# A change to a kernel

A Trainium2 kernel in Tile. Each change is traced through the code before it is run; then its result is given, and at the end why.

## The inputs

From the reference program:

~~~python
D_MODEL = 1024
BATCH = 1
SEQ = 512
DEPTH = 2
DEC_BATCH = 1
DEC_SEQ = 32
PAST_LEN = 512
CHUNK = 64
N_EVEN = (DEPTH + 1) // 2
N_ODD = DEPTH // 2
MIX_WIDTH = D_MODEL
SB_WIDTH = MIX_WIDTH // 2
SB_HEAD_DIM = 64
N_SB_HEADS = SB_WIDTH // SB_HEAD_DIM
SB_SCALE = SB_HEAD_DIM ** -0.5
Q_BLOCK = 128
D_RNN = MIX_WIDTH // 2
N_LRU_BLOCKS = 8
LRU_BLOCK = D_RNN // N_LRU_BLOCKS
CONV_W = 4
LRU_C = 8.0
IN_WIDTH = 3 * SB_WIDTH + 2 * D_RNN
POOL_WINDOWS = (2, 4, 8, 16)
N_POOL_GROUPS = len(POOL_WINDOWS)
POOL_GROUP = D_MODEL // N_POOL_GROUPS
POOL_BUF = max(POOL_WINDOWS) - 1
D_FF = -(-8 * D_MODEL // (3 * 256)) * 256
EPS = 1e-6
kernel_name = "stickbreak_rglru_pool_streaming_step"
_drawn_inputs = setup_inputs
def setup_inputs(seed: int = 0) -> dict:
    key = jax.random.key(seed)
    ks = jax.random.split(key, 32)
    def nrm(k, shape, scale=1.0):
        return jax.random.normal(k, shape, jnp.float32) * scale
    a0 = jax.random.uniform(ks[14], (N_EVEN, D_RNN), jnp.float32, minval=0.9, maxval=0.999) ** (1.0 / LRU_C)
    return {
        "x_prompt": nrm(ks[0], (BATCH, SEQ, D_MODEL)),
        "x_sample": nrm(ks[1], (DEC_BATCH, DEC_SEQ, D_MODEL)),
        "cache_sb_k": nrm(ks[2], (N_EVEN, DEC_BATCH, PAST_LEN, N_SB_HEADS, SB_HEAD_DIM)),
        "cache_sb_v": nrm(ks[3], (N_EVEN, DEC_BATCH, PAST_LEN, N_SB_HEADS, SB_HEAD_DIM)),
        "state_lru_h": nrm(ks[4], (N_EVEN, DEC_BATCH, D_RNN), 0.5),
        "state_lru_conv": nrm(ks[5], (N_EVEN, DEC_BATCH, CONV_W - 1, D_RNN)),
        "state_pool": nrm(ks[6], (N_ODD, DEC_BATCH, POOL_BUF, D_MODEL)),
        "hyb_w_in": nrm(ks[7], (N_EVEN, D_MODEL, IN_WIDTH), D_MODEL ** -0.5),
        "hyb_conv_w": nrm(ks[8], (N_EVEN, CONV_W, D_RNN), CONV_W ** -0.5),
        "hyb_conv_b": nrm(ks[9], (N_EVEN, D_RNN), 0.01),
        "hyb_rg_w": nrm(ks[10], (N_EVEN, N_LRU_BLOCKS, LRU_BLOCK, LRU_BLOCK), LRU_BLOCK ** -0.5),
        "hyb_rg_b": nrm(ks[11], (N_EVEN, D_RNN), 0.01),
        "hyb_ig_w": nrm(ks[12], (N_EVEN, N_LRU_BLOCKS, LRU_BLOCK, LRU_BLOCK), LRU_BLOCK ** -0.5),
        "hyb_ig_b": nrm(ks[13], (N_EVEN, D_RNN), 0.01),
        "hyb_lambda": jnp.log(a0) - jnp.log1p(-a0),
        "hyb_w_out": nrm(ks[15], (N_EVEN, MIX_WIDTH, D_MODEL), MIX_WIDTH ** -0.5),
        "pool_w": nrm(ks[16], (N_ODD, N_POOL_GROUPS, POOL_GROUP, POOL_GROUP), POOL_GROUP ** -0.5),
        "pool_scale": 1.0 + nrm(ks[17], (N_ODD, D_MODEL), 0.1),
        "norm_mix": 1.0 + nrm(ks[18], (DEPTH, D_MODEL), 0.1),
        "norm_ffn": 1.0 + nrm(ks[19], (DEPTH, D_MODEL), 0.1),
        "ffn_gate": nrm(ks[20], (DEPTH, D_MODEL, D_FF), D_MODEL ** -0.5),
        "ffn_up": nrm(ks[21], (DEPTH, D_MODEL, D_FF), D_MODEL ** -0.5),
        "ffn_down": nrm(ks[22], (DEPTH, D_FF, D_MODEL), D_FF ** -0.5),
        "norm_final": 1.0 + nrm(ks[23], (D_MODEL,), 0.1),
    }
def setup_inputs(seed=0):
    import zlib
    import numpy as np
    out = dict(_drawn_inputs(seed))
    spreads = {}
    factors = {'hyb_rg_b': 8.0, 'hyb_ig_b': 8.0}
    for name, (base, spread) in spreads.items():
        noise = np.random.default_rng([zlib.crc32(name.encode()), seed]).standard_normal(out[name].shape)
        drawn = base * np.exp(spread * noise) if base else spread * noise
        out[name] = __import__('jax').numpy.asarray(drawn.astype(out[name].dtype))
    for name, factor in factors.items():
        out[name] = (out[name] * factor).astype(out[name].dtype)
    return out
~~~

## The kernel

This version passes the check below. Parts that the changes do not touch are left out, as marked.

~~~python
import math
from contextlib import ExitStack
import concourse.bass as bass
import concourse.tile as tile
from concourse import mybir
from concourse.masks import make_identity
from concourse._compat import with_exitstack
F32 = mybir.dt.float32
F32R = mybir.dt.float32r
AF = mybir.ActivationFunctionType
ALU = mybir.AluOpType
P = 128
NS, NP = 32, 512
T = NS + NP
HN = T // 2
HALVES = ((0, slice(0, HN)), (1, slice(HN, T)))
LAST = (slice(0, NS + 256), slice(NS + 256, T))
D = 1024
KD = D // P
# ... lines 20 to 33 left out
):
    nc = tc.nc
    ve, ac, gp, pe = nc.vector, nc.scalar, nc.gpsimd, nc.tensor
    cst = ctx.enter_context(tc.tile_pool(name="cst", bufs=1))
    big = ctx.enter_context(tc.tile_pool(name="big", bufs=1))
    s2 = ctx.enter_context(tc.tile_pool(name="s2", bufs=2))
# ... lines 40 to 55 left out
    def small(t="sm"):
        return psm.tile([P, 512], F32, tag=t, name=nm(t))
# ... lines 58 to 85 left out
    gvec = cst.tile([KD, P], F32, name="gvec")
# ... lines 87 to 95 left out
    for r0, n, src in (
# ... lines 97 to 107 left out
    ):
        gp.dma_start(vec[r0 : r0 + n], src)
# ... lines 110 to 113 left out
                         compare_op=ALU.is_gt, fill=0.0, base=0, channel_multiplier=1)
    mone = cst.tile([P, NS], F32, name="mone")
    gp.tensor_scalar(mone, m01, -1.0, 1.0, op0=ALU.mult, op1=ALU.add)
    cols0 = cst.tile([P, KD], F32, name="cols0")
    pc = small()
    pe.transpose(pc[:, :KD], gvec, ident[:KD, :KD])
    ve.tensor_copy(cols0, pc[:, :KD])
    cols = cst.tile([P, 96], F32, name="cols")
    col = lambda i: cols[:, i : i + 1] if i >= KD else cols0[:, i : i + 1]
    def load_w(src, nk):
        raw = wp.tile([P, 8, P], F32, tag="raw", name=nm("raw"))
        nc.sync.dma_start(raw[:, :nk], src.rearrange("(k p) m -> p k m", p=P))
        hi = wp.tile([P, 8, P], F32R, tag="whi", name=nm("whi"))
        ac.activation(hi[:, :nk], raw[:, :nk], AF.Copy)
        lo = wp.tile([P, 8, P], F32R, tag="wlo", name=nm("wlo"))
        ve.tensor_tensor(lo[:, :nk], raw[:, :nk], hi[:, :nk].bitcast(F32), op=ALU.subtract)
        return hi, lo
    def mm3(ps, w, wi, xh, xl, first, last, parts):
        wh, wl = w
        seq = [(wh, xh), (wh, xl), (wl, xh)]
        for j, (a, b) in enumerate(seq):
            for h, s in parts:
                pe.matmul(ps[:, h, : s.stop - s.start], lhsT=a[:, wi, :], rhs=b[:, s],
                          start=first and j == 0, stop=last and j == 2)
    def gemm_steps(ps, src, xh, xl, order=None, parts=HALVES):
        n = src.shape[0] // P
        step = 8 if n == 8 else n // 2
        w = [None]
        def one(pos, j, i):
            if j == 0:
                w[0] = load_w(src[pos * P : (pos + step) * P, :], step)
            mm3(ps, w[0], i, xh[pos + i], xl[pos + i], pos + j == 0, pos + j == n - 1, parts)
        return [lambda a=(pos, j, i): one(*a)
                for pos in range(0, n, step) for j, i in enumerate(order or range(step))]
    def gemm(*a, **k):
        for f in gemm_steps(*a, **k):
            f()
    x = big.tile([P, KD, T], F32, name="x")
    def finish_rs(ss, parts):
        rt = s2.tile([P, 8], F32, tag="rt", name=nm("rt"), bufs=1)
        for r, c0, c1 in parts:
            act(rt[r, c0:c1], ss[r, c0:c1], AF.Sqrt, bias=eps[r], scale=1.0 / D)
            ve.reciprocal(rt[r, c0:c1], rt[r, c0:c1])
        return rt
    def spread(r, rt, ts, bank):
        pb = bank(), bank()
        for t, s in enumerate(ts):
            n = s.stop - s.start
            o = pb[0][:, P * t : P * t + n] if t < 4 else pb[1][:, :n]
            pe.transpose(o, rt[:n, t : t + 1].to_broadcast([n, P]), ident[:n, :n])
        ac.activation(r[:, ts[0].start : ts[3].stop], pb[0], AF.Copy)
        ac.activation(r[:, ts[4]], pb[1][:, : ts[4].stop - ts[4].start], AF.Copy)
    class Norm:
        def __init__(self, gcol):
            self.gcol, self.bank = gcol, small
            self.xh, self.xl = [], []
            self.acc = s2.tile([P, T + NS], F32, tag="nacc", name=nm("nacc"), bufs=1)[:, :T]
        def square(self, k):
            if k == 0:
                ac.activation(self.acc, x[:, k], AF.Square)
            else:
                t = s2.tile([P, T + NS], F32, tag="nsq", name=nm("nsq"), bufs=1)[:, :T]
                ac.activation(t, x[:, k], AF.Square)
                ve.tensor_add(self.acc, self.acc, t)
        def tiles(self, k):
            return [lp.tile([P, T], F32R, tag=f"x{p}{k}", name=nm("x" + p)) for p in "hl"]
        def split(self, k, f=None):
            g = col(self.gcol + k)
            h, l = self.tiles(k)
            (f or ac.activation)(h, x[:, k], AF.Copy, scale=g)
            ve.scalar_tensor_tensor(l, x[:, k], g, h.bitcast(F32), op0=ALU.mult, op1=ALU.subtract)
            self.xh.append(h)
            self.xl.append(l)
        def add(self, k):
            self.split(k)
            self.square(k)
        def rs_tok(self, parts):
            phase("sqrt_and_others")
            pr = self.bank()
            sl = []
            for r0, c, a in parts:
                o = (slice(r0, r0 + a.shape[1]), c, c + 1)
                pe.matmul(pr[o[0], c : c + 1], lhsT=a, rhs=ones[:, 0:1], start=True, stop=True)
                sl.append(o)
            return finish_rs(pr, [(slice(0, P), 0, 4)] + sl[4:])
        def rs(self):
            r = self.r = s2.tile([P, T], F32, tag="rs", name=nm("rs"), bufs=1)
            ts = [slice(P * t, min(T, P * (t + 1))) for t in range(5)]
            rt = self.rs_tok([(0, t, self.acc[:, s]) for t, s in enumerate(ts)])
            return lambda: spread(r, rt, ts, self.bank)
    class Norm2(Norm):
        def tiles(self, k):
            b = fb(k, "xs")
            return rr(b[:, :T]), rr(b[:, T:])
    class Forms(Norm):
        names = ("b11", "n1", "n2", "b21", "t3", "t4", "b22")
        def __init__(self, gcol, t0):
            super().__init__(gcol)
            self.f, self.d, self.t0 = {}, {}, t0
        def tmp(self, i):
            b = hp.tile([P, T], F32, tag=f"h{'hl'[i % 2]}{self.t0 + i // 2}", name=nm("tmp"))
            return b[:, :HN], b[:, HN:]
        def form(self, n):
            if n not in self.f:
                i = 2 * self.names.index(n)
                if i == 12:
                    b = fb(12, n)
                    b = b[:, :1088], b[:, 1088:]
                else:
                    b = fb(i, n), fb(i + 1, n)
                self.f[n] = [rr(t).rearrange("p (k c) -> p k c", k=4) for t in b]
            return self.f[n]
        def put(self, n, j, src, scale=None):
            h, l = [t[:, j] for t in self.form(n)]
            if scale is None:
                ac.activation(h, src, AF.Copy)
                ve.tensor_tensor(l, src, h.bitcast(F32), op=ALU.subtract)
            else:
                ac.activation(h, src, AF.Copy, scale=scale)
                ve.scalar_tensor_tensor(l, src, scale, h.bitcast(F32), op0=ALU.mult, op1=ALU.subtract)
        def add(self, k):
            j, g = k % 4, col(self.gcol + k)
            x0, x1 = x[:, k, :HN], x[:, k, HN:]
            if k < 4:
# ... lines 238 to 240 left out
                self.put("b11", j, x0, g)
                ve.tensor_tensor(d, x0, x1, op=ALU.subtract)
                self.put("n1", j, d, g)
            else:
                d, g0 = self.d[j], col(self.gcol + j)
# ... lines 246 to 248 left out
                self.put("n2", j, q, -1.0)
                self.put("b21", j, x0, g)
                ve.scalar_tensor_tensor(r, x[:, j, HN:], g0, t, op0=ALU.mult, op1=ALU.subtract)
                self.put("t3", j, r, -1.0)
                ve.scalar_tensor_tensor(q, x0, g, q, op0=ALU.mult, op1=ALU.subtract)
                self.put("t4", j, q, -1.0)
                self.put("b22", j, t)
            self.square(k)
    class LateForms(Forms):
        def block(self, k, h):
            j = k % 4
            if k >= 4 or not h:
                return [t[:, j] for t in self.form("b21" if k >= 4 and not h else "b22" if h else "b11")]
            if ("b12", j - j % 2) not in self.f:
                self.f["b12", j - j % 2] = [rr(t) for t in self.tmp2(4 + j // 2)]
            return [t[:, HN * (j % 2) : HN * (j % 2 + 1)] for t in self.f["b12", j - j % 2]]
        def tmp2(self, i):
            return [hp.tile([P, T], F32R if i > 3 else F32, tag=f"h{p}{i}", name=nm("tmp")) for p in "hl"]
        def add(self, k, at):
            gk, (j, i) = col(self.gcol + k), (k % 4, k % 4 // 2)
            bs = [(x[:, k, s], *self.block(k, h)) for h, s in HALVES]
            for src, h, _ in bs:
                ac.activation(h, src, AF.Copy, scale=gk)
            sq = self.acc if k == 0 else hp.tile([P, T], F32, tag=f"h{'hl'[k % 2]}0", name=nm("nsq"))
            ac.activation(sq, x[:, k], AF.Square)
            def low():
                for src, h, l in bs:
                    ve.scalar_tensor_tensor(l, src, gk, h.bitcast(F32), op0=ALU.mult, op1=ALU.subtract)
# ... lines 277 to 282 left out
            at(1, low)
            if k < 4:
                h, l = [b[:, j] for b in self.form("n1")]
                at(1, lambda: ve.tensor_tensor(d, x[:, k, :HN], x[:, k, HN:], op=ALU.subtract))
                at(2, lambda: ac.activation(h, d, AF.Copy, scale=gk))
                at(3, lambda: ve.scalar_tensor_tensor(l, d, gk, h.bitcast(F32), op0=ALU.mult, op1=ALU.subtract))
            else:
                at(1, lambda: ac.activation(t, x[:, k, HN:], AF.Copy, scale=gk))
        def sum(self, n, i, at):
            g = lambda k: col(self.gcol + k)
            d, t, q = [b[i] for b in (self.d, self.t, self.q)]
            o = d if n == "t3" else q
            h, l = [b[:, 2 * i : 2 * i + 2] for b in self.form(n)]
            def value():
                for j in range(2):
                    k = 2 * i + j
                    if n == "n2":
                        ve.scalar_tensor_tensor(q[:, j], d[:, j], g(k), t[:, j], op0=ALU.mult, op1=ALU.add)
                    elif n == "t3":
                        ve.scalar_tensor_tensor(d[:, j], x[:, k, HN:], g(k), t[:, j], op0=ALU.mult, op1=ALU.subtract)
                    else:
                        ve.scalar_tensor_tensor(q[:, j], x[:, 4 + k, :HN], g(4 + k), q[:, j], op0=ALU.mult, op1=ALU.subtract)
            at(0, value)
            at(1, lambda: ac.activation(h, o, AF.Copy, scale=-1.0))
            at(2, lambda: ve.scalar_tensor_tensor(l, o, -1.0, h.bitcast(F32), op0=ALU.mult, op1=ALU.subtract))
# ... lines 308 to 311 left out
    for t in range(4):
        for h in range(2):
            px = small(("sm", "z")[h])
# ... lines 315 to 317 left out
    pxs = small()
    for k in range(KD):
        pe.transpose(pxs[:, NS * k : NS * (k + 1)], xsin[:NS, P * k : P * (k + 1)], ident[:NS, :NS])
    ve.tensor_copy(x[:, :, 0:NS], pxs[:, : NS * KD].rearrange("p (k s) -> p k s", k=KD))
    for k in range(KD):
        n0.split(k, act)
    pc = small()
    pe.transpose(pc[:, :96], vec, ident[:96, :96])
    ve.tensor_copy(cols, pc[:, :96])
    junk = scr("sB")
    ss = cst.tile([P, 8], F32, name="ss")
    for t in range(4):
        ac.activation(junk, xin[t], AF.Square, accum_out=ss[:, t : t + 1])
    ac.activation(junk[:NS], xsin[:NS], AF.Square, accum_out=ss[:NS, 4:5])
    phase("sqrt_and_others")
    rt = finish_rs(ss, [(slice(0, P), 0, 4), (slice(0, NS), 4, 5)])
    rs = s2.tile([P, T], F32, tag="rs", name="rs0", bufs=1)
    spread(rs, rt, [slice(NS + P * t, NS + P * (t + 1)) for t in range(4)] + [slice(0, NS)], small)
    rsv = half(rs)
    kcs = [lp.tile([P, 512], F32, tag=f"kc{i}", name=nm("kc")) for i in range(2)]
    bdr, bdi = [t.rearrange("p (c o) -> p c o", c=4) for t in kcs]
    for t, src in ((bdr, rg_w), (bdi, ig_w)):
        gp.memset(t, 0.0)
        wv = src[0].rearrange("(c two) i o -> two i c o", two=2)
        gp.dma_start(t[0:64, :, 0:64], wv[0])
        gp.dma_start(t[64:128, :, 64:128], wv[1])
    sp = cst.tile([P, 4], F32, name="sp")
# ... lines 345 to 351 left out
    ve.tensor_scalar(ly, lq_, 2.0, None, op0=ALU.add)
# ... lines 353 to 361 left out
    ve.scalar_tensor_tensor(sp, lq_, 2.0, ly2, op0=ALU.mult, op1=ALU.add)
# ... lines 363 to 365 left out
    ve.tensor_scalar(sp2, sp, 2.0, None, op0=ALU.mult)
# ... lines 367 to 370 left out
    for c in range(4):
        ps = accp()
        gemm(ps, W0[:, 1536 + P * c : 1536 + P * (c + 1)], n0.xh, n0.xl)
# ... lines 374 to 376 left out
        ve.tensor_mul(U[:, 3:35], ps[:, 0, 0:NS], rs[:, 0:NS])
        ve.tensor_mul(U[:, 38 : 38 + HN - NS], ps[:, 0, NS:HN], rs[:, NS:HN])
        ve.tensor_mul(U[:, 38 + HN - NS : 550], ps[:, 1, :HN], rs[:, HN:])
# ... lines 380 to 388 left out
        for bd, dst, gi in ((bdr, tr, 0), (bdi, ti, 4)):
            for s, e in ((0, 274), (274, LT)):
                pg = small("z" if s else "sm")
# ... lines 392 to 411 left out
    def states_out():
        pst = small()
# ... lines 414 to 437 left out
    mh = [hp.tile([P, T], F32R, tag=f"hh{p}", name=nm("mh")) for p in range(4)]
    ml = [hp.tile([P, T], F32R, tag=f"hl{p}", name=nm("ml")) for p in range(4)]
# ... lines 440 to 445 left out
        ve.tensor_tensor_scan(r, r, r, 1.0, op0=ALU.mult, op1=ALU.min)
# ... lines 447 to 509 left out
    parts = {}
# ... lines 511 to 516 left out
        parts[name, p] = h, l
# ... lines 518 to 535 left out
    def steps(src, xh, xl, out, **k):
        ps = []
        def first(f):
            ps.append(accp())
            fs.extend(gemm_steps(ps[0], src, xh, xl, **k))
        fs = []
        def go(j):
            if j == 0:
                first(None)
            fs[j]()
            if j == KD - 1:
                out(ps[0])
        return [lambda j=j: go(j) for j in range(KD)]
# ... lines 549 to 552 left out
    def sample_z(r):
        s = slice(64 * r, 64 * r + 64)
        zp, zq = small("z"), small("z")
        for p in range(4):
            o = slice(32 * p, 32 * p + 32)
# ... lines 558 to 568 left out
    def sample_t(r, new):
        z = wts["s", r]
        pw = small()
# ... lines 572 to 580 left out
    def sample_o(r):
        wt, wn = wts["s", r, 0], wts["s", r, 1]
        po = small()
# ... lines 584 to 588 left out
        for p in range(4):
            o = slice(32 * p, 32 * p + 32)
            ve.tensor_copy(at[o, 64 * r : 64 * r + 64], po[o, 64 * p : 64 * p + 64])
    def sample_out():
        pt = small()
        pe.transpose(pt[:, :P], at, ident)
        for p in range(4):
            ac.activation(mh[p][:, 0:NS], pt[:, NS * p : NS * (p + 1)], AF.Copy)
        for p in range(4):
            ve.tensor_tensor(ml[p][:, 0:NS], pt[:, NS * p : NS * (p + 1)], mh[p][:, 0:NS].bitcast(F32), op=ALU.subtract)
    def gate(c):
        def out(ps):
            g = hp.tile([P, T], F32, tag=f"hh{4 + c}", name=nm("G"))
            ve.tensor_mul(half(g), ps[:, :, :HN], rsv)
            t = s2.tile([P, T], F32, tag=("nacc", "nsq")[c % 2], name=nm("gt"), bufs=1)
            ac.activation(t, g, AF.Square, scale=0.044715 ** 0.5)
            ve.scalar_tensor_tensor(t, t, 1.0, g, op0=ALU.add, op1=ALU.mult)
            act(t, t, AF.Tanh, scale=(2.0 / math.pi) ** 0.5)
            ve.scalar_tensor_tensor(t, t, 1.0, g, op0=ALU.add, op1=ALU.mult)
            ve.scalar_tensor_tensor(t, t, 0.5, H[c], op0=ALU.mult, op1=ALU.mult)
            h = hp.tile([P, T], F32R, tag=f"hh{4 + c}", name=nm("mh"))
            l = hp.tile([P, T], F32R, tag=f"hl{4 + c}", name=nm("ml"))
            ac.activation(h, t, AF.Copy)
            ve.tensor_tensor(l, t, h.bitcast(F32), op=ALU.subtract)
            mh.append(h)
            ml.append(l)
        return steps(W0[:, 2048 + P * c : 2048 + P * (c + 1)], n0.xh, n0.xl, out)
    def add_x(ps, m):
        ve.tensor_add(half(x[:, m]), half(x[:, m]), ps[:, :, :HN])
    n1 = []
    def mix_out(m):
        def out(ps):
            add_x(ps, m)
            if m > 1:
                n1[0].add(m)
        return steps(w_out[0][:, P * m : P * (m + 1)], mh, ml, out, order=(4, 5, 6, 0, 1, 2, 7, 3))
    main = [f for p in range(4) for f in qkv(p)] + [f for c in range(4) for f in gate(c)]
    main += [f for pair in zip(mix_out(0), mix_out(1)) for f in pair]
    small_ones = [(4 + 2 * p, cached_k, p) for p in range(4)] + [(20, states_out)]
    us = []
    for p in range(4):
        at_k, at_v = 24 * p + 15 + 3, 24 * p + 23 + 3
        small_ones += [(at_k, k_tok, p), (at_k + 2, k_smp, p), (at_v, v_tok, p), (at_v + 3, v_smp, p)]
        us += [(at_k + 1 + 5 * i, at_v + 2, (unit_z, unit_t, unit_o), (p, i)) for i in range(4)]
    us += [(110 + 6 * r, 0, (sample_z, sample_t, sample_o), (r,)) for r in range(2)]
# ... lines 634 to 640 left out
    with tc.manual_schedule(engines={mybir.EngineType.PE}):
        for n, f in enumerate(main):
# ... lines 643 to 658 left out
    def give(*ts):
        for t in ts:
# ... lines 661 to 663 left out
    class Steps:
# ... lines 665 to 668 left out
        def tick(self, sup=None):
# ... lines 670 to 674 left out
            if sup:
                sup.ahead()
# ... lines 677 to 680 left out
    class Supply:
        def __init__(self, l, plain=False):
            self.l, self.raw, self.w, self.start = l, {}, {}, None
            self.ops = []
            for fp in range(PAIRS):
                self.base = 22 * fp - (6 if plain else 8) * bool(fp)
                (self.pair if fp or not plain else self.plain)(fp)
# ... lines 688 to 690 left out
        def due(self, fp):
            k = (fp - 1) // 2
            fs = [f for f in (4 * k - 2, 4 * k - 1, 4 * k + 1, 4 * k) if f >= 0]
            return fs if fp else [], (0, 1) if fp == PAIRS else (1 - fp % 2,)
        def rows(self, fp, at):
            fs, hs = self.due(fp)
            for (t0, t1), (f, h) in zip(at, [(f, h) for h in hs for f in fs[::2]]):
# ... lines 698 to 700 left out
                self.split(t1, (f // 2, h), (f // 2, h))
        def row(self, f, h):
            return [t.rearrange("p (i c) -> p i c", i=2)[:, f % 2] for t in self.need((f // 2, h))]
        def op(self, at, cost, f):
            self.ops.append((self.base + at, cost, f))
        def load(self, at, n, f):
            def go():
                self.raw[n] = slot(f"r{n[0]}")
                f(self.raw[n])
            self.op(at, 1, go)
        def split(self, at, n, *drop):
            def go():
                hi, lo, raw = slot(f"h{n[0]}", F32R), slot(f"l{n[0]}", F32R), self.raw[n]
                ac.activation(hi, raw, AF.Copy)
                ve.tensor_tensor(lo, raw, hi.bitcast(F32), op=ALU.subtract)
                self.w[n] = hi, lo
                give(*[self.raw.pop(d) for d in drop])
            self.op(at, 2, go)
        def blocks(self, at, n, *which):
            def go(t):
                for b, (f, kh) in enumerate(which):
                    for u, src in enumerate((ffn_gate, ffn_up)):
                        w = src[self.l][512 * kh : 512 * (kh + 1), P * f : P * (f + 1)].rearrange("(k p) m -> p k m", p=P)
# ... lines 724 to 728 left out
        def add(self, at, n, a, b, *drop):
            def go():
                t = self.raw[n] = slot(f"r{n[0]}")
                ve.tensor_add(t, self.raw[a], self.raw[b])
                give(*[self.raw.pop(d) for d in drop])
            self.op(at, 1, go)
        def pair(self, fp):
            n = lambda s: (s, fp)
            f0, f1 = 2 * fp, 2 * fp + 1
            self.blocks(-19, n("t1"), (f1, 0), (f1, 1))
            self.blocks(-17, n("a11"), (f0, 0))
            self.split(-11, n("a11"))
            self.split(-9, n("t1"))
            self.add(-8, n("t2"), n("t1"), n("a11"), n("t1"), n("a11"))
            self.blocks(-6, n("t3"), (f1, 0), (f0, 0))
            self.rows(fp, ((-4, 2), (-3, 3)))
            self.split(0, n("t2"))
            self.blocks(0, n("a12"), (f0, 1))
            self.blocks(2, n("a22"), (f1, 1))
            self.split(4, n("t3"), n("t3"))
            self.split(6, n("a12"))
            self.add(7, n("t4"), n("t2"), n("a12"), n("t2"), n("a12"))
            self.split(8, n("a22"), n("a22"))
            self.split(10, n("t4"), n("t4"))
        def plain(self, fp):
            for j, (t0, t1) in enumerate(((-20, -12), (-18, -10), (-9, -5), (-8, -4))):
                n = f"a{j // 2 + 1}{j % 2 + 1}", fp
                self.blocks(t0, n, (2 * fp + j // 2, j % 2))
                self.split(t1, n, n)
        def ahead(self):
            if self.start is None:
# ... lines 760 to 762 left out
        def need(self, n):
            while n not in self.w:
                self.ops.pop(0)[2]()
            return self.w[n]
        def done(self, n):
            give(*self.w.pop(n))
    supply = Supply(0)
    supply.need(("t1", 0))
    n1.append(Forms(16, 8))
    n1[0].add(0)
    n1[0].add(1)
    ORDER = (("a11", "b11"), ("t1", "n1"), ("t2", "n2"), ("t3", "t3"), ("a12", "b21"), ("a22", "t4"), ("t4", "b22"))
    def block_product(sup, nin, fp, i, u, o, first):
        a, b = ORDER[i]
        (wh, wl), (bh, bl) = [v(w) for w in sup.need((a, fp))], nin.form(b)
        mms = [m for k in range(4) for m in ((wh[:, u, k], bh[:, k]), (wh[:, u, k], bl[:, k]))]
        mms += [(wl[:, u, k], bh[:, k]) for k in range(4)]
        for n, (lt, r) in enumerate(mms):
            pe.matmul(o, lhsT=lt, rhs=r, start=first and n == 0, stop=n == 11, skip_group_check=True)
    early = {}
    with tc.manual_schedule(engines={mybir.EngineType.PE}):
        for m in range(2, KD):
            if m == KD - 1:
                for i, u in ((0, 0), (0, 1), (1, 0)):
                    early[i, u] = small("z" if i else "sm")[:, :HN]
                    block_product(supply, n1[0], 0, i, u, early[i, u], True)
            for f in mix_out(m):
                f()
    for guard in (wg, hg, pguard):
        guard.__exit__(None, None, None)
    hp = ctx.enter_context(tc.tile_pool(name="hp2", bufs=1, side="right", reuse_waits="tile"))
    sc = ctx.enter_context(tc.tile_pool(name="sc2", bufs=2, side="right", reuse_waits="tile"))
    sl2 = ctx.enter_context(tc.tile_pool(name="sl2", bufs=1, side="right", reuse_waits="tile"))
    spare += range(6, 17)
    pone = ctx.enter_context(tc.tile_pool(name="pone", bufs=4, space=bass.MemoryType.PSUM, reuse_waits="tile"))
    n1[0].bank = lambda: one("sc")
    def one(n):
        return pone.tile([P, 512], F32, tag="one", name=nm(n))
    def hidden(n, t, f, hid):
        a, b = [hp.tile([P, T], F32R, tag=f"h{p}{f % 6}", name=nm("h" + p)) for p in "hl"]
        def low():
            ve.tensor_tensor(b, t, a.bitcast(F32), op=ALU.subtract)
            hid[f] = a, b
        beat.later(n, lambda: ac.activation(a, t, AF.Copy))
        beat.later(n + 1, low)
    def plain(sup, nin, hid):
        s, out = [sc.tile([P, 2 * T], F32, tag=t, bufs=1, name=nm(t)).rearrange("p (f c) -> p f c", f=2) for t in "su"]
        acc = {}
        def mm(i, us, k, bank=None):
            for u in us:
                n = f"a{i + 1}{k // 4 + 1}", 0
                wh, wl = [v(w)[:, u, k % 4] for w in sup.need(n)]
                for h in range(2):
                    if k == 0:
                        acc[i, u, h] = bank()[:, :HN]
                    bh, bl = nin.block(k, h)
                    for j, (a, b) in enumerate(((wh, bh), (wh, bl), (wl, bh))):
                        pe.matmul(acc[i, u, h], lhsT=a, rhs=b, start=k == 0 and j == 0, stop=k == KD - 1 and j == 2,
                                  skip_group_check=True)
            if k % 4 == 3 and us[-1]:
                sup.done(n)
        def gate_out(i):
            for h, c in HALVES:
                ve.tensor_mul(s[:, i, c], acc[i, 0, h], nin.r[:, c])
            beat.later(1, lambda: act(s[:, i], s[:, i], AF.Silu))
            beat.later(2, lambda: ve.tensor_mul(s[:, i], s[:, i], nin.r))
        def up_out(i):
            for h, c in HALVES:
                ve.tensor_mul(out[:, i, c], acc[i, 1, h], s[:, i, c])
            hidden(1, out[:, i], i, hid)
        return mm, gate_out, up_out
    def strassen(sup, nin, fp, hid, early):
        st = {}
        def product(i, u):
            if i == 0 and u == 0:
                st["s"], st["u"] = [sc.tile([P, 2 * T], F32, tag=t, bufs=1, name=nm(t)).rearrange("p (f c) -> p f c", f=2) for t in "su"]
            if i == 0:
                st["abc", u] = [sc.tile([P, HN], F32, tag=t, name=nm(t)) for t in "abc"]
            bank = "XZXXYXZ"[i]
            first = i in (0, 1, 4)
            if first:
                st[bank, u] = early.get((i, u)) or (small("z") if bank == "Z" else one("xy"))[:, :HN]
            o = st[bank, u]
            sup.need((ORDER[i][0], fp))
            beat.tick(sup)
            if (i, u) not in early:
                block_product(sup, nin, fp, i, u, o, first)
            if u:
                sup.done((ORDER[i][0], fp))
            pa, pb, pc = st["abc", u]
            s, out = st["s"], st["u" if u else "s"]
            h0, h1 = slice(0, HN), slice(HN, T)
            def gate(j):
                ve.tensor_mul(s[:, j, h1], s[:, j, h1], nin.r[:, h1])
                beat.later(1, lambda: act(s[:, j], s[:, j], AF.Silu))
                beat.later(2 if j else 1, lambda: ve.tensor_mul(s[:, j], s[:, j], nin.r))
            if i == 0:
                ac.activation(pa, o, AF.Copy)
            elif i == 2:
                ac.activation(pb, o, AF.Copy)
            elif i == 3:
                ac.activation(pc, o, AF.Copy)
                Z = st["Z", u]
                beat.later(1, lambda: ve.scalar_tensor_tensor(out[:, 1, h1], Z, -1.0, pc, op0=ALU.mult, op1=ALU.subtract))
            elif i == 4:
                ve.tensor_tensor(out[:, 0, h0], o, pa, op=ALU.add)
                if not u:
                    beat.later(1, lambda: ve.tensor_mul(s[:, 0, h0], s[:, 0, h0], nin.r[:, h0]))
            elif i == 5 and u == 0:
                ve.scalar_tensor_tensor(s[:, 1, h0], o, -1.0, nin.r[:, h0], op0=ALU.mult, op1=ALU.mult)
                gate(1)
            elif i == 5:
# ... lines 875 to 878 left out
                hidden(2, out[:, 1], 2 * fp + 1, hid)
            elif i == 6 and u == 0:
                ve.tensor_tensor(s[:, 0, h1], o, pb, op=ALU.add)
                gate(0)
            elif i == 6:
                ve.tensor_tensor(out[:, 0, h1], o, pb, op=ALU.add)
                beat.later(1, lambda: ve.tensor_mul(out[:, 0], out[:, 0], s[:, 0]))
                hidden(1, out[:, 0], 2 * fp, hid)
        return [lambda i=i, u=u: product(i, u) for i in range(7) for u in range(2)]
    def ffn(sup, nin, after=None, mid={}, last=None, first=None):
        hid = {} if first is None else first
        def down(fp):
            fs, hs = sup.due(fp)
            def bank(m, hf, s):
                beat.tick(sup)
                while any(f not in hid for f in fs):
                    beat.tick(sup)
                c = slice(P * (m % 4), P * (m % 4 + 1))
                ps = small()[:, :HN]
                for i, f in enumerate(fs):
                    (wh, wl), (a, b) = sup.row(f, m // 4), hid[f]
                    for j, (lt, r) in enumerate(((wh, a), (wh, b), (wl, a))):
                        pe.matmul(ps, lhsT=lt[:, c], rhs=r[:, s], start=i == 0 and j == 0,
                                  stop=i == len(fs) - 1 and j == 2)
                xs = x[:, m, s]
                ve.tensor_add(xs, xs, ps)
                if hf and m % 4 == 3:
                    for f in fs[::2]:
                        sup.done((f // 2, m // 4))
            return [lambda a=(m, hf, s): bank(*a) for h in hs for m in range(4 * h, 4 * h + 4) for hf, s in HALVES] if fs else []
        def last_down():
            fs, _ = sup.due(PAIRS)
            groups = [(0, 1)] + [(m,) for m in range(2, KD)]
            for ms in groups:
                ps = {(m, h): one("ps")[:, :HN] for m in ms for h in range(2)}
                for i, f in enumerate(fs):
                    for (m, h), o in ps.items():
                        (wh, wl), (a, b) = sup.row(f, m // 4), hid[f]
                        c, s = slice(P * (m % 4), P * (m % 4 + 1)), HALVES[h][1]
                        for j, (lt, r) in enumerate(((wh, a), (wh, b), (wl, a))):
                            pe.matmul(o, lhsT=lt[:, c], rhs=r[:, s], start=i == 0 and j == 0,
                                      stop=i == len(fs) - 1 and j == 2, skip_group_check=True)
                    if i % 2 or len(ms) > 1:
                        beat.tick(sup)
                for (m, h), o in ps.items():
                    xs = x[:, m, HALVES[h][1]]
                    ve.tensor_add(xs, xs, o)
                for m in ms:
                    beat.later(1, lambda m=m: after(m))
            beat.flush()
            for h in range(2):
                for f in fs[::2]:
                    sup.done((f // 2, h))
        for fp in range(PAIRS):
            if fp or first is None:
                prods, sums = strassen(sup, nin, fp, hid, {} if fp or first is not None else early), down(fp)
                for n, f in enumerate(prods):
                    if (fp, n) in mid:
                        mid[fp, n]()
                    f()
                    few = len(sup.due(fp)[0]) < 4
                    for _ in range(n > 3 if few else 0 if n < 5 else 3 if n == 5 else 1):
                        if sums:
                            sums.pop(0)()
        if last:
# ... lines 944 to 947 left out
        return hid
    BW = HN - NS - P
    NL = 512 - P - 3 * BW
    TS = [(NS, P)] + [(NS + P - 15 + BW * t, P) for t in range(3)] + [(T - NL - 15, NL + 15), (0, NS)]
    bm = hp.tile([P, 4 * BW], F32, name="bm").rearrange("p (g c) -> p g c", g=4)
    bf = hp.tile([P, 512], F32, name="bf").rearrange("p (g c) -> p g c", g=4)
    bl = big.tile([P, 512], F32, tag="ko", name="bl")[:, : 4 * (NL + NS)].rearrange("p (g c) -> p g c", g=4)
    def band(o, win, off):
        n = o.shape[1]
        gp.affine_select(o, o, pattern=[[1, n]], compare_op=ALU.is_ge, fill=0.0, base=off, channel_multiplier=-1)
        gp.affine_select(o, o, pattern=[[-1, n]], compare_op=ALU.is_ge, fill=0.0, base=win - 1 - off, channel_multiplier=1)
    eye = big.tile([P, P], F32, name="eye")[:, :BW]
    eyl = cst.tile([P, NL], F32, name="eyl")[: NL + 15]
    def bands(*gs):
        if 0 in gs:
            gp.memset(eye, 1.0)
            band(eye, 1, 15)
            gp.memset(eyl, 1.0)
            band(eyl, 1, 15)
        for g in gs:
            win = WINDOWS[g]
            gp.memset(bf[:, g], 1.0 / win)
            gp.memset(bm[:, g], 1.0 / win)
            for c in range(win - 1):
                gp.memset(bf[:, g, c : c + 1], 1.0 / (c + 1))
            band(bf[:, g], win, 0)
            band(bm[:, g], win, 15)
            gp.tensor_sub(bf[:, g], bf[:, g], ident)
            gp.tensor_sub(bm[:, g], bm[:, g], eye)
            sa = bl[0:NS, g, NL:]
            gp.memset(sa, 1.0 / win)
            band(sa, win, 0)
            gp.tensor_sub(sa, sa, ident[:NS, :NS])
            ha = bl[32:47, g, NL:]
            gp.memset(ha, 1.0 / win)
            band(ha, win, 15)
            la = bl[: NL + 15, g, :NL]
            gp.memset(la, 1.0 / win)
            band(la, win, 15)
            gp.tensor_sub(la, la, eyl)
# ... lines 988 to 995 left out
    hist = big.tile([P, P], F32, tag="at", name="hist")[:, :120].rearrange("p (k t) -> p k t", k=KD)
    ptb = []
    def pool_hist(i):
        pw, hraw = pool["w"], pool["hraw"]
        if not i:
            ph = small()
            pe.transpose(ph[:, :120], hraw[:120, :P], ident[:120, :120])
            ve.tensor_copy(hist, ph[:, :120].rearrange("p (t k) -> p k t", k=KD))
# ... lines 1004 to 1007 left out
        phh = small()
# ... lines 1009 to 1013 left out
    n2 = []
    def after0(m, *_):
        if m == 0:
            n2.append(Norm2(8))
            pool["h"] = rr(fb(12, "pwh")[:, :2048])
            pool["lb"] = fb(10, "pwl"), fb(11, "pwl")
        n2[0].add(m)
        if m >= 4:
            g = m - 4
            pw = pool["w"]
            h = pool["h"][:, 512 * g : 512 * (g + 1)]
            ac.activation(h, pw[g], AF.Copy)
            pwl.append(rr(pool["lb"][g // 2][:, 512 * (g % 2) : 512 * (g % 2 + 1)]))
            ve.tensor_tensor(pwl[g], pw[g], h.bitcast(F32), op=ALU.subtract)
    def scales(n):
        n.out = n.rs()
        phase("silu_and_others")
    ET = mybir.EngineType
    queues = {ET.PE, ET.DVE, ET.Activation, ET.SP}
    with tc.manual_schedule(engines=queues):
        ffn(supply, n1[0], after0, {(0, 3): lambda: scales(n1[0]), (0, 7): lambda: n1[0].out(), **{(2 * g + 2, 4): lambda g=g: bands(g) for g in range(4)},
                                    (PAIRS - 1, 7): pool_load,
                                    (PAIRS - 1, 12): lambda: pool_hist(0)}, lambda: [pool_hist(i) for i in (1, 2)])
    n2 = n2[0]
    pwh = pool["h"]
    pts = [ptb[0][:, 512 * i : 512 * (i + 1)] for i in range(2)]
    na30 = cst.tile([P, 30], F32, name="na30")
    pst = cst.tile([P, KD, 30], F32, name="pst")
    for o, c0 in ((0, NS - 15), (15, T - 15)):
        ve.tensor_copy(na30[:, o : o + 15], n2.acc[:, c0 : c0 + 15])
        gp.tensor_mul(pst[:, :, o : o + 15], x[:, :, c0 : c0 + 15],
                      cols[:, 8:16].unsqueeze(2).to_broadcast([P, KD, 15]))
    a2 = n2.acc
    ptm = [slot("ptm") for t in range(5)]
    def pool_in(pi, t, i):
        c, n = TS[t]
        for k in range(4 * i, 4 * i + 4):
            o = pi[:n, 256 * (k // 2 % 2) : 256 * (k // 2 % 2 + 1)]
            hi, lo = pwh[:, 256 * k : 256 * (k + 1)], pwl[k // 2][:, 256 * (k % 2) : 256 * (k % 2 + 1)]
            for j, (l, r) in enumerate(((n2.xh[k], hi), (n2.xl[k], hi), (n2.xh[k], lo))):
                pe.matmul(o, lhsT=l[:, c : c + n], rhs=r, start=k % 2 == 0 and j == 0, stop=k % 2 == 1 and j == 2)
    def pool_mid(pi, t, i, eng):
        n = TS[t][1]
        o = (pts[i] if t == 5 else ptm[t][:, 512 * i : 512 * (i + 1)])[:n]
        if eng:
            ve.tensor_scalar(o, pi[:n], rt[:n, t : t + 1], None, op0=ALU.mult)
        else:
            ac.activation(o, pi[:n], AF.Copy, scale=rt[:n, t : t + 1])
    def pool_state(hf):
        pq = one("pq")
# ... lines 1064 to 1066 left out
        ac.activation(so[:30], pq[:30], AF.Copy, scale=rt[:30, 6:7])
# ... lines 1068 to 1071 left out
    def after(n, f):
        todo.setdefault(step[0] + n, []).append(f)
    def due():
        step[0] += 1
        for f in todo.pop(step[0], []):
            f()
    step = [0]
    def pool_out(m):
        g, i = m // 2, m // 4
        c = slice(P * m, P * (m + 1))
        ci = slice(P * (m % 4), P * (m % 4 + 1))
        pa, pb = small("z"), small()
        for o, l, r in (
            (pa[:, NS : NS + P], ptm[0][:, c], bf[:, g]),
            (pa[:, NS + P : HN], ptm[1][:, c], bm[:, g]),
            (pb[:, :BW], ptm[2][:, c], bm[:, g]),
            (pb[:, BW : 2 * BW], ptm[3][:, c], bm[:, g]),
            (pa[:, :NS], pts[i][:47, ci], bl[:47, g, NL:]),
            (pb[:, 2 * BW : HN], ptm[4][: NL + 15, c], bl[: NL + 15, g, :NL]),
        ):
            pe.matmul(o, lhsT=l, rhs=r, start=True, stop=True)
        for h, pp in enumerate((pa, pb)):
            xs = x[:, m, h * HN : (h + 1) * HN]
            ve.scalar_tensor_tensor(xs, pp[:, :HN], col(40 + m), xs, op0=ALU.mult, op1=ALU.add)
        due()
        n3.add(m, after)
    with tc.manual_schedule(engines=queues):
        supply = Supply(1, plain=True)
        for _ in range(2):
            supply.ops.pop(0)[2]()
        banks = {}
        def into(t, i):
            banks[t, i] = (small if t == 0 and not i else lambda: small("z") if t < 3 and not i else one("pi"))()
            pool_in(banks[t, i], t, i)
        def mid(*ts):
            for n, (t, i) in enumerate(ts):
                pool_mid(banks[t, i], t, i, n % 2)
        supply.need(("a12", 0))
        for _ in range(2):
            supply.ops.pop(0)[2]()
        for t in range(6):
            into(t, 0)
        rt = n2.rs_tok([(0, j, a2[:, c : c + n]) for j, (c, n) in enumerate(TS)] + [(0, 6, na30)])
# ... lines 1115 to 1121 left out
        for m in range(KD):
# ... lines 1123 to 1128 left out
            else:
                if m == 3:
                    mid((5, 1))
                    first = {}
# ... lines 1133 to 1185 left out
        def out(t):
            s, dst = TT[t]
            n = s.stop - s.start
            y = slot("y")
            q = fss[:n, 3 * t : 3 * t + 3]
            for h in range(2):
                ac.activation(y[:n, 512 * h : 512 * (h + 1)], fin[t][h][:n], AF.Square, accum_out=q[:, h : h + 1])
            ve.tensor_add(q[:, 2:3], q[:, 0:1], q[:, 1:2])
            act(q[:, 2:3], q[:, 2:3], AF.Sqrt, bias=eps[:n], scale=1.0 / D)
            ve.reciprocal(q[:, 2:3], q[:, 2:3])
            for h in range(2):
                c = slice(512 * h, 512 * (h + 1))
                ve.scalar_tensor_tensor(y[:n, c], fin[t][h][:n], q[:, 2:3], grow[:n, c], op0=ALU.mult, op1=ALU.mult)
                (ac if h else nc.sync).dma_start(dst[:, c], y[:n, c])
            give(y)
# ... lines 1201 to 1211 left out
    with tc.manual_schedule(engines=queues):
        final(supply, ffn(supply, n3, first=first))
# ... lines 1214 to 1244 left out
~~~

## The check

Each version is built for the chip and then run in the instruction-level simulator with its race detector on. The run must end, and the outputs must be finite and agree with the reference within bounds. A version can fail by a data race, a semaphore race, a deadlock, NaN or inf, wrong values, a read of memory that it has not written, or a refusal by the build. The simulator fills memory that was never written with NaN and refuses most reads of bytes that still belong to an earlier tile. Tile gives a tile its slot at its first write; tiles of one tag take their slots in the order in which the code first writes them, while other ready work may be reordered; a deadlock over slots is found when the kernel is built.

## Change 1, to the kernel above

~~~diff
--- before.py
+++ after.py
@@ -1031,7 +1031,7 @@
     ET = mybir.EngineType
     queues = {ET.PE, ET.DVE, ET.Activation, ET.SP}
     with tc.manual_schedule(engines=queues):
-        ffn(supply, n1[0], after0, {(0, 3): lambda: scales(n1[0]), (0, 7): lambda: n1[0].out(), **{(2 * g + 2, 4): lambda g=g: bands(g) for g in range(4)},
+        ffn(supply, n1[0], after0, {(0, 7): lambda: scales(n1[0]), (0, 10): lambda: n1[0].out(), **{(2 * g + 2, 4): lambda g=g: bands(g) for g in range(4)},
                                     (PAIRS - 1, 7): pool_load,
                                     (PAIRS - 1, 12): lambda: pool_hist(0)}, lambda: [pool_hist(i) for i in (1, 2)])
     n2 = n2[0]
~~~

### Trace

1. The diff has one hunk with two altered keys in the `mid` dictionary of the first `ffn` call. `scales(n1[0])` moves from `(0, 3)` to `(0, 7)`, and `n1[0].out()` moves from `(0, 7)` to `(0, 10)`. Touched: tile `r` (pool `s2`, tag `rs`, `bufs=1`), tile `rt`, the "one" banks of `pone` taken through `n1[0].bank`, and the activation-table phases. No shape or operand changes.

2. What the callbacks do. `scales` calls `n.out = n.rs()`. `rs` creates `r = self.r = s2.tile([P, T], F32, tag="rs", ..., bufs=1)`, computes `rt` through `rs_tok`, and returns `lambda: spread(r, rt, ts, self.bank)`. Thus `scales` only makes the name `nin.r` and writes `rt`. The bytes of `r` are written solely by `spread`: `ac.activation(r[:, ts[0].start : ts[3].stop], pb[0], AF.Copy)` and the following copy for `ts[4]`. Both run when `n1[0].out()` is called.

3. Callback numbering. `strassen` returns products `for i in range(7) for u in range(2)`, so n = 2i + u. n=0 is (0,0), n=7 is (3,1), n=8 is (4,0), n=9 is (4,1), n=10 is (5,0), n=13 is (6,1). `if (fp, n) in mid: mid[fp, n]()` precedes `f()`. So `r` is now named before (3,1) and written before (5,0). `n.out` exists at n=10 because n=7 set it, so no missing attribute arises.

4. Is any bank short? `rs_tok` takes one "one" slot at n=7, the two Y products take one each at n=8 and n=9 through `one("xy")`, and `spread` takes two at n=10. That is five tiles over `bufs=4`. The fifth reuses the slot of `pr`, whose readers in `finish_rs` come at n=7, earlier in queue order. The Y banks need no release for this. The bank suspicion closes.

5. Activation tables. `rs_tok` enters `phase("sqrt_and_others")` and `scales` then enters `phase("silu_and_others")`, both at n=7. The first Silu comes from `gate(1)`, called in product (5,0), n=10, and deferred by `beat.later(1, ...)`. No Silu precedes the `phase("silu_and_others")` of `scales`.

6. Who reads `nin.r` first? For i == 0, 2 and 3 the code uses only `pa`, `pb`, `pc` and `Z`. At n=8, i == 4 and u == 0, so the code does `ve.tensor_tensor(out[:, 0, h0], o, pa, op=ALU.add)` and then `beat.later(1, lambda: ve.tensor_mul(s[:, 0, h0], s[:, 0, h0], nin.r[:, h0]))`. Does this deferred read wait until n=10?

7. Each product calls `beat.tick(sup)` before its own block. At n=8 the tick is past when the lambda is registered, so distance 1 lands on the next tick, that of n=9. The body of `Steps` is partly left out, but the printed later twin, `after` and `due`, stores at `step[0] + n` and increments before popping, which is the same reading. Nothing ticks in between: for fp=0, `due` gives an empty `fs`, so `down(0)` returns `[]`.

8. Therefore the multiply by columns 0..271 of `r` is emitted during n=9, while `spread` is emitted before n=10. Before the change `spread` ran at n=7, two products ahead of the read. Could Tile repair the order? DVE and Activation are in `queues` of `manual_schedule`, and a dependency is formed from an earlier traced write; the read has none. The later `spread` instead becomes a write after that read.

9. What do those bytes hold? Tag `rs` has one buffer, earlier held by `rs0`. The new tile takes its slot only at its first write, which has not occurred. The read thus meets either another tile's bytes or bytes without a write under this name. The simulator refuses such a read, ahead of any comparison of finite values.

10. The remaining reads close: `s[:, 1, h0]` in product (5,0) reads `nin.r[:, h0]` after `mid[0, 10]` ran; `gate(1)` and `gate(0)` follow it. `n1[0].acc` is complete before n=7, as `n1[0].add(m)` ended with the mix outputs.

11. Ranking: the single fault is the product (4,0) deferred multiply, which reads `nin.r` one product before `out()` writes it. It is fixed by program order. A build refusal or slot deadlock over the unwritten tile is a lesser possibility, as is a left-out `tick` that counts one later. The forecast is a failure by a read of unwritten or foreign memory.

Verdict before the run: it reads memory that it has not written, or goes out of bounds (chance of passing: 6 in 100).

### Result

The version read memory that it had not written, or went out of bounds.

~~~text
RuntimeError: Attempt to read data for sbuf tensor rs_513_3372 (id: 373) accessed memory that's potentially conflicting with
  - rs0_243 (line 334, id: 40)
~~~

## Trying a fix

Steps 7 and 8 found this fault. Tensor `rs_513_3372` (id 373) is the tile that `n1[0].rs()` names; `rs0_243` (id 40, line 334) still holds its bytes. With the deferred multiply left where it is, a repair must emit `spread` before the tick of product 9; key `(0, 9)` does so and keeps `scales` moved.

~~~diff
--- before.py
+++ after.py
@@ -1032,5 +1032,5 @@
     queues = {ET.PE, ET.DVE, ET.Activation, ET.SP}
     with tc.manual_schedule(engines=queues):
-        ffn(supply, n1[0], after0, {(0, 7): lambda: scales(n1[0]), (0, 10): lambda: n1[0].out(), **{(2 * g + 2, 4): lambda g=g: bands(g) for g in range(4)},
+        ffn(supply, n1[0], after0, {(0, 7): lambda: scales(n1[0]), (0, 9): lambda: n1[0].out(), **{(2 * g + 2, 4): lambda g=g: bands(g) for g in range(4)},
                                     (PAIRS - 1, 7): pool_load,
                                     (PAIRS - 1, 12): lambda: pool_hist(0)}, lambda: [pool_hist(i) for i in (1, 2)])
~~~

The callback for product 9 runs before that product's `beat.tick(sup)`, so `spread` writes `r` before the deferred multiply is emitted. The four banks then go to `pr`, the first Y bank and the two of `spread`; the second Y bank reuses that of `pr`, read by then. Both phases still precede the first Silu. The small remaining risk is a bank order or a left-out user of the beat that the early stop hid. Chance of passing: 92 in 100.

The patched version passed the check.

The run confirms that `spread` before product 9 satisfies the check; it does not prove the left-out tick count or anything on a chip, where the patched version was not run. The patch cures the fault: the write now precedes the deferred read. `scales` stays at `(0, 7)`; `out()` keeps two of the three products by which the change delayed it. The cause's "must emit `spread` before the tick of product 9" rests on step 7's reading of the left-out body of `Steps`.

## Why change 1 failed

The rule comes from the check's text: most reads of bytes still owned by an earlier tile are refused. Before the change, `(0, 7): lambda: n1[0].out()` wrote `r` before product (4,0) registered its multiply, so the read had an earlier write in program order for Tile to make it wait for.

A chip would be harmed (not run): by the code the multiply precedes the write, so it would take whatever lies there, likely the first norm's scales.

The trace in hindsight. The forecast before the first run was right. Steps 6 to 8 decided it, and the pass of the patched version agrees with them.

Step 2, "`scales` only makes the name `nin.r` and writes `rt`": it also takes `pr`, writes it by matmuls, and calls `phase` for two table sets. Step 6, "uses only `pa`, `pb`, `pc` and `Z`": all three also read `o`, and i == 3 also writes `out[:, 1, h1]`, though none of these touches `nin.r`.

Step 7 rested on the left-out body of `Steps`, inferred from `after` and `due`; the failing result supports that reading, because one tick later the read would follow `out()`. That result also settles step 9's alternative: the bytes belonged to `rs0`. Step 11's doubts about a build refusal or slot deadlock did not occur.

To carry over. When a callback that writes a tile is moved later in a step list, find the first reader, deferred ones included, and count the step at which it is emitted against the step of the tile's actual first write, not of the call that names it.
